# A change to a kernel

A Trainium2 kernel in raw Bass. Each change is traced through the code before it is run; then its result is given, and at the end why.

## The inputs

From the reference program:

~~~python
D_MODEL = 2048
BATCH = 1
SEQ = 256
DEPTH = 1
RMS_EPS = 1e-6
ROPE_THETA = 10000.0
MIX_WIDTH = D_MODEL
HG_WIDTH = MIX_WIDTH // 2
HG_DK = 128
HG_DV = 128
HG_HEADS = HG_WIDTH // HG_DV
HG_CHUNK = 64
NSA_WIDTH = MIX_WIDTH - HG_WIDTH
NSA_DH = 64
NSA_HEADS = NSA_WIDTH // NSA_DH
NSA_KV = 2
NSA_REP = NSA_HEADS // NSA_KV
CMP_LEN = 32
CMP_STRIDE = 16
CMP_HIDDEN = 256
SEL_LEN = 64
SEL_TOP = 16
WINDOW = 512
Q_BLOCK = 128
MEM_LEN = 256
X_HEADS = 4
X_DH = 128
D_FF = ((8 * D_MODEL // 3) + 255) // 256 * 256
IN_SIZES = (HG_HEADS * HG_DK, HG_HEADS * HG_DK, HG_WIDTH, HG_WIDTH,
            NSA_WIDTH,
            NSA_KV * NSA_DH, NSA_KV * NSA_DH,
            NSA_KV * NSA_DH, NSA_KV * NSA_DH,
            NSA_KV * NSA_DH, NSA_KV * NSA_DH,
            NSA_HEADS * 3)
D_IN = sum(IN_SIZES)
kernel_name = "hybrid_hgrn2_nsa_macaron_layer"
~~~

The reference program's inputs, by name, type and shape:

~~~text
x: float32 [1, 256, 2048]
mem: float32 [1, 256, 2048]
positions: int32 [1, 256]
ffn1_norm: float32 [1, 2048]
ffn1_w_gate: float32 [1, 2048, 5632]
ffn1_w_up: float32 [1, 2048, 5632]
ffn1_w_down: float32 [1, 5632, 2048]
mix_norm: float32 [1, 2048]
w_in: float32 [1, 2048, 5936]
hgrn_lb_logits: float32 [2, 1024]
hgrn_out_norm: float32 [1, 1024]
nsa_cmp_pe: float32 [1, 32, 64]
nsa_cmp_k_w1: float32 [1, 2048, 256]
nsa_cmp_k_w2: float32 [1, 256, 64]
nsa_cmp_v_w1: float32 [1, 2048, 256]
nsa_cmp_v_w2: float32 [1, 256, 64]
w_out: float32 [1, 2048, 2048]
xattn_norm: float32 [1, 2048]
mem_norm: float32 [1, 2048]
xattn_wq: float32 [1, 2048, 512]
xattn_wk: float32 [1, 2048, 512]
xattn_wv: float32 [1, 2048, 512]
xattn_wo: float32 [1, 512, 2048]
ffn2_norm: float32 [1, 2048]
ffn2_w_gate: float32 [1, 2048, 5632]
ffn2_w_up: float32 [1, 2048, 5632]
ffn2_w_down: float32 [1, 5632, 2048]
final_norm: float32 [2048]
~~~

## The kernel

This version passes the check below. Parts that the changes do not touch are left out, as marked.

~~~python
from contextlib import ExitStack
import concourse.bass as bass
from concourse import mybir
P = 128
F32 = mybir.dt.float32
F32R = mybir.dt.float32r
I32 = mybir.dt.int32
U8 = mybir.dt.uint8
ALU = mybir.AluOpType
ACT = mybir.ActivationFunctionType
AX_X = mybir.AxisListType.X
D = 2048
SEQ = 256
NT = SEQ // P
MEM = 256
EPS = 1e-6
D_FF = 5632
HG_HEADS, HG_D = 8, 128
HG_W = HG_HEADS * HG_D
NSA_HEADS, NSA_KV, DH = 16, 2, 64
REP = NSA_HEADS // NSA_KV
CMP_LEN, CMP_STRIDE, CMP_HIDDEN = 32, 16, 256
N_CMP = (SEQ - CMP_LEN) // CMP_STRIDE + 1
CPAD = 16
X_HEADS, X_DH = 4, 128
D_IN = 4 * HG_W + NSA_HEADS * DH + 6 * NSA_KV * DH + NSA_HEADS * 3
C_NSA = 4 * HG_W
C_KV = NSA_HEADS * DH
# ... lines 29 to 37 left out
NW = 512
KT_U = 2
SLOTS = 4
KD = D // P
KF = D_FF // P
U_G = KD // KT_U
U_D = KF // KT_U
FF_CHUNKS = D_FF // NW
D_CHUNKS = D // NW
IN_GROUPS = ([(C_NSA + C_KV, NW), (C_NSA + C_KV + NW, D_IN - C_NSA - C_KV - NW),
# ... lines 48 to 56 left out
OUT_ORDER = ([(n, j) for n in (0, 1) for j in (4, 5)] + [(n, j) for n in (0, 1) for j in (6, 7)]
             + [(n, j) for n in (2, 3) for j in (4, 5, 6, 7)])
OUT_NSA = len(OUT_ORDER)
# ... lines 60 to 62 left out
U_OUT = U_IN + len(MID)
FILL_ROPE, FILL_ROPED, FILL_Q, FILL_K, FILL_CMP = 1, 2, 2, 2, U_G
FILL_HID, FILL_KV, FILL_SC, FILL_PC = 2, 2, 2, 4
_LEFT = (len(MID) - 4 * U_G - 8 * FILL_ROPE - FILL_ROPED - FILL_Q - FILL_K - FILL_CMP - FILL_HID - FILL_KV - FILL_SC
         - FILL_PC)
SLOTS_U, SLOTS_ALL = 32, 36
ITEM_UNITS = [_LEFT * (i + 1) // SLOTS_U - _LEFT * i // SLOTS_U for i in range(SLOTS_U)]
HG_STEPS = 3 + 2 * 7
HG_FILL = (0, 1, 2, 4, 7, 10, 13, 16)
assert U_IN + 4 * U_G + 8 * FILL_ROPE + FILL_ROPED + FILL_Q + FILL_K == U_CMP
U_MEMK = U_OUT + U_G * D_CHUNKS
U_XQ = U_MEMK + U_G
# ... lines 75 to 83 stand in the diff
assert len(XO_GATE) == U_XOG * D_CHUNKS + 2
U_DN2 = U_GU2 + 2 * U_G * FF_CHUNKS
U_END = U_DN2 + U_D * D_CHUNKS
B_H1 = 0
B_MIXN = B_H1 + FF_CHUNKS
# ... lines 89 to 93 left out
V_F1, V_MIX, V_XA, V_MEM, V_F2, V_LB, V_PE, V_HG = 0, 16, 32, 48, 64, 80, 96, 112
V_ROWS = 120
# ... lines 96 to 98 left out
CB = 32
N_IN = 5
def layer_program(nc, a, c, out):
    with ExitStack() as ctx:
        def sem(name):
            return ctx.enter_context(nc.semaphore(name))
# ... lines 105 to 116 left out
        xT_hi = put("xT_hi", [P, KD, SEQ], F32R)
        xT_lo = put("xT_lo", [P, KD, SEQ], F32R)
        xt_end = at[0]
        w_raw_at = at[0]
        w_raw = put("w_raw", [P, SLOTS, KT_U, NW], F32)
        w_hi = put("w_hi", [P, SLOTS, KT_U, NW], F32R)
        w_lo = put("w_lo", [P, SLOTS, KT_U, NW], F32R)
# ... lines 124 to 132 left out
        ident = put("ident", [P, P], F32)
# ... lines 134 to 140 left out
        vec = put("vec", [P, V_ROWS], F32)
# ... lines 142 to 162 left out
        xt_raw = place("xt_raw", [P, KD, SEQ], 0)
        warm_up = place("warm_up", [P, P], 16384)
        z_qf = place("z_qf", [P, NT, 2 * HG_W], 0)
# ... lines 166 to 193 left out
        xt = at_xT
# ... lines 195 to 224 left out
        psum = ctx.enter_context(nc.psum_tensor("psum", [P, 8, 512], F32))
# ... lines 226 to 229 left out
        hturn = [psum[:, 4 + 2 * b:6 + 2 * b, :].rearrange("p b (k t) -> p (b k) t", t=SEQ) for b in range(2)]
        w_loaded = [sem(f"w_loaded{i}") for i in range(SLOTS)]
        w_hi_ready = sem("w_hi_ready")
        w_lo_ready = sem("w_lo_ready")
# ... lines 234 to 240 left out
        xt_loaded = [sem(f"xt_loaded{i}") for i in range(U_G)]
# ... lines 242 to 246 left out
        memt_lo = sem("memt_lo")
        xs_hi = sem("xs_hi")
        xs_lo = sem("xs_lo")
# ... lines 250 to 262 left out
        z_ready = sem("z_ready")
# ... lines 264 to 287 left out
        s_taken = sem("s_taken")
# ... lines 289 to 293 left out
        o_hi = sem("o_hi")
        o_taken = sem("o_taken")
        x_part = sem("x_part")
        x_parted = sem("x_parted")
        f_turned = sem("f_turned")
# ... lines 299 to 304 stand in the diff
        hq_turned = sem("hq_turned")
        hq_taken = sem("hq_taken")
        kf_ready = sem("kf_ready")
        dg_done = sem("dg_done")
        dg_taken = sem("dg_taken")
        qk_ready = sem("qk_ready")
        lv_done = sem("lv_done")
# ... lines 312 to 318 left out
        ho_done = sem("ho_done")
# ... lines 320 to 350 left out
        def cols(w, j, c0, width):
            return w[KT_U * P * j:KT_U * P * (j + 1), c0:c0 + width].rearrange("(k p) n -> p k n", p=P)
        def dyn_cols(w, j, chunk):
            return w[KT_U * P * j:KT_U * P * (j + 1), bass.ts(chunk, NW)].rearrange("(k p) n -> p k n", p=P)
        @block.sync
        def _(sp):
            def load(u, slot, src, first=False):
                if not first:
                    sp.wait_ge(w_lo_ready, u - (SLOTS - 1))
                sp.dma_start(w_raw[:, slot, :, 0:src.shape[2]], src).then_inc(w_loaded[slot], 16)
            def load_mem(i):
                sp.dma_start(mem_x[i % 2][:], a["mem"][:, i * NW:(i + 1) * NW].rearrange("(t p) n -> p t n", p=P))\
                  .then_inc(mem_loaded[i % 2], 16)
            def load_memt(i):
                sp.dma_start(memt_raw[i % 2][:], a["memt"][4 * P * i:4 * P * (i + 1), :].rearrange("(k p) t -> p k t", p=P))\
                  .then_inc(memt_loaded[i % 2], 16)
            def load_xt(j):
                sp.dma_start(xt_raw[:, KT_U * j:KT_U * j + KT_U, :],
                             a["xt"][KT_U * P * j:KT_U * P * (j + 1), :].rearrange("(k p) t -> p k t", p=P))\
                  .then_inc(xt_loaded[j], 16)
            def gate_up(u0, wg, wu, k0):
# ... lines 372 to 378 stand in the diff
                    if not k0 and k in X_AT:
                        n = X_AT.index(k)
                        sp.dma_start(x[:, :, n * NW:(n + 1) * NW],
                                     a["x"][:, n * NW:(n + 1) * NW].rearrange("(t p) n -> p t n", p=P))\
                          .then_inc(x_loaded[n], 16)
                with sp.Fori(1, FF_CHUNKS) as ch:
                    for k, w in enumerate((wg, wu)):
                        for j in range(U_G):
                            kk = U_G * k + j
                            load(u0 + 2 * U_G * ch + kk, (u0 + kk) % SLOTS, dyn_cols(w, j, ch))
            def down(u0, w):
                for n in range(D_CHUNKS):
                    for j in range(U_D):
                        u = u0 + U_D * n + j
# ... lines 393 to 395 left out
                        if u in (U_DN1 + 20, U_DN1 + 21):
                            sp.wait_ge(mem_sq, u - U_DN1 - 19)
                            load_mem(u - U_DN1 - 18)
                        load(u, u % SLOTS, cols(w, j, n * NW, NW))
            sp.dma_start(vec[:], a["vec"]).then_inc(vec_loaded, 16)
            gate_up(U_GU1, a["g1"], a["u1"], 0)
            down(U_DN1, a["d1"])
            for i, (g, j) in enumerate(MID):
                if i == 2 * U_G:
                    sp.wait_ge(z_ready, 1)
                    sp.dma_start(lvl_f32[:], c["lvl_mask"]).then_inc(mask_loaded, 16)
                src = cols(a["cw1"], j, 0, NW) if g == CMP else cols(a["w_in"], j, *IN_GROUPS[g])
                load(U_IN + i, (U_IN + i) % SLOTS, src)
            for i, (n, j) in enumerate(OUT_ORDER):
                u = U_OUT + i
                if i == OUT_NSA + SLOTS:
# ... lines 412 to 423 stand in the diff
                load(u, u % SLOTS, cols(a["g2"], j, 0, NW) if n == GATE2 else cols(a["wo"], j, n * NW, NW))
            gate_up(U_GU2, a["g2"], a["u2"], 2)
            sp.wait_ge(xo_lo, 2)
            sp.dma_start(fnorm[:], a["fn"].rearrange("(o n) -> o n", o=1).broadcast_to([P, D]))\
              .then_inc(fn_loaded, 16)
            down(U_DN2, a["d2"])
            for t in range(NT):
                rows = slice(t * P, (t + 1) * P)
                sp.wait_ge(out_ready, 2 * t + 1)
                sp.dma_start(out[rows, 0:C_ACT], x[:, t, 0:C_ACT]).then_inc(stored, 16)
                if t == 0:
                    sp.wait_ge(out_scaled, 1)
                    sp.dma_start(out[rows, C_ACT:D - NW], x[:, t, C_ACT:D - NW]).then_inc(stored, 16)
                sp.wait_ge(out_ready, 2 * t + 2)
                sp.dma_start(out[rows, D - NW:], hb[:, t, :]).then_inc(stored, 16)
            sp.wait_ge(stored, 16 * 6)
        @block.scalar
        def _(act):
# ... lines 442 to 446 left out
            def split(u, slot, turn_no, first=False):
                act.wait_ge(w_loaded[slot], 16 * turn_no)
                if not first:
                    act.wait_ge(unit_done, u - (SLOTS - 1))
                nc.scalar.activation(w_hi[:, slot], w_raw[:, slot], ACT.Copy).then_inc(w_hi_ready, 1)
# ... lines 452 to 455 left out
            def fill(n):
                for _ in range(n):
                    step(U_IN + mid[0])
                    mid[0] += 1
            def take(b, pos, dst, kt, scale=None, junk=None):
                act.wait_ge(turned, b + 1)
                if scale is None:
                    nc.scalar.activation(dst[:, kt:kt + 4, :] if isinstance(kt, int) else dst[:, bass.ts(kt[0], 4), :],
                                         turn[pos], ACT.Copy).then_inc(turn_hi, 1)
                    return
                for j in range(4):
                    last = nc.scalar.activation(dst[:, kt + j, :], turn[pos][:, j, :], ACT.Copy,
                                                scale=vec[:, scale + j:scale + j + 1])
# ... lines 469 to 491 left out
            def split_cols(dst, kt, src, k0, scale, done, count=4):
                for j in range(count):
                    last = nc.scalar.activation(dst[:, kt + j, :], src[:, k0 + j, :], ACT.Copy,
                                                scale=vec[:, scale + j:scale + j + 1])
                last.then_inc(done, 1)
            def split_x(j):
                act.wait_ge(xt_loaded[j], 16)
                split_cols(xT_hi, KT_U * j, xt_raw, KT_U * j, V_F1 + KT_U * j, xs_hi, KT_U)
            def split_mem(n):
                act.wait_ge(memt_loaded[n % 2], 16 * (n // 2 + 1))
                split_cols(ffT_hi, MEM_T + 4 * n, memt_raw[n % 2], 0, V_MEM + 4 * n, memt_hi)
            def mem_squares(n):
                act.wait_ge(mem_loaded[n % 2], 16 * (n // 2 + 1))
                for t in range(NT):
                    last = nc.scalar.activation(sg[:, t, :], mem_x[n % 2][:, t, :], ACT.Square,
# ... lines 507 to 526 stand in the diff
                def body(ch, first):
                    for k in range(2 if first and base_c else 0, 2 * U_G):
                        u = u0 + 2 * U_G * ch + k
                        if first and k == 4 and b_x3 is not None:
                            take(b_x3, 0, xT_hi, 12, s_x3 + 12)
                        if first and not base_c and k < U_G - SLOTS:
                            split_x(SLOTS + k)
                        split(u + SLOTS, (u0 + k) % SLOTS, (u0 + k) // SLOTS + 2 + (2 * U_G // SLOTS) * ch)
                        if k == 4 and not first:
                            take(b_h - 1 + ch, 0, ffT_hi, (ch - 1,))
                        if first and base_c and k in (2, 3, 5):
# ... lines 538 to 542 left out
                        if first and not base_c:
                            if k == 10:
                                act.dma_start(ident[:], c["ident"]).then_inc(ident_loaded, 16)
# ... lines 546 to 551 left out
                        if k == (U_G - 1 if base_c or not first else U_G + 5):
                            act.wait_ge(unit_done, u0 + 2 * U_G * ch + U_G)
                            if first:
                                if base_c:
                                    act.wait_ge(h_ready, base_c)
                            else:
                                act.wait_ge(h_ready, base_c + ch)
# ... lines 559 to 561 left out
                            for t in range(NT):
                                last = nc.scalar.activation(sg[:, t, :], src[:, t, :], ACT.Silu,
                                                            scale=rstd[:, norm, t:t + 1])
# ... lines 565 to 701 left out
            def out_fill(n):
                for _ in range(n):
                    i = out_at[0]
                    out_at[0] += 1
                    step(U_OUT + i)
                    if i in (OUT_ORDER.index((0, 7)) + 2, OUT_ORDER.index((1, 7)) + 2):
                        c, u = OUT_ORDER[i - 2][0], U_OUT + i - 2
                        act.wait_ge(unit_done, u + 1)
                        nc.scalar.activation(out_nsa[c][:], pair[c][:], ACT.Copy).then_inc(x_part, 1)
# ... lines 711 to 715 left out
            def take_o(k):
                t, g = k // 2, k % 2
                act.wait_ge(pv_done, REP * (k + 1))
                nc.scalar.activation(nsa_hi[:, 4 * g:4 * g + 4, t * P:(t + 1) * P],
                                     psum[:, 7, :].rearrange("p (j s) -> p j s", s=P), ACT.Copy).then_inc(o_hi, 1)
            def take_pair(i):
# ... lines 722 to 724 left out
                nc.scalar.activation(probT[:, :, 0:2 * P], psum[:, 6, :].rearrange("p (x s) -> p x s", x=2),
                                     ACT.Copy).then_inc(pT_ready, 2)
# ... lines 727 to 745 left out
            nc.scalar.activation(att_x[:].rearrange("p h s -> p (h s)"),
                                 psum[:, 6:8, :].rearrange("p b n -> p (b n)"), ACT.Copy).then_inc(cross_taken, 1)
            out_fill(1)
            for t in range(NT):
                act.wait_ge(ho_done, t + 1)
# ... lines 751 to 756 left out
            out_fill(2)
            for m in range(2):
                take(B_MIX + m, m, mix_hi, 4 * m, V_HG + 4 * m)
            out_fill(1)
            for i, n in enumerate(OUT_COLS):
                for j in range(4):
                    out_fill(1)
                    if j == 3 and i:
                        take(B_XAN + i - 1, 0, xT_hi, 4 * OUT_COLS[i - 1], V_XA + 4 * OUT_COLS[i - 1])
                    if 4 * i + j in MEMT_AT:
                        split_mem(MEMT_AT.index(4 * i + j))
                if i < 2:
                    act.wait_ge(x_ready, 4 + i + 1)
# ... lines 770 to 775 stand in the diff
                if j == 3:
                    take(B_XAN + 3, 0, xT_hi, 4 * OUT_COLS[3], V_XA + 4 * OUT_COLS[3])
                if j == 6:
                    root(N_XA)
            for j in range(U_G):
                step(U_XQ + j)
                if j == 2:
                    act.wait_ge(turned, B_KX + 1)
                    nc.scalar.activation(kxT[:, 0:2, :], turn[0][:, 0:2, :], ACT.Copy).then_inc(turn_hi, 1)
# ... lines 785 to 787 left out
            nc.scalar.activation(qxT[:], turn[0], ACT.Copy).then_inc(qx_taken, 1)
            step(U_MEMV + 2)
            for h in range(X_HEADS):
                act.wait_ge(xm_ready, h + 1)
                for t in range(NT):
                    last = nc.scalar.activation(px[:, h, t, :], psum[:, 4 + h, t * MEM:(t + 1) * MEM], ACT.Exp,
                                                scale=X_DH ** -0.5, bias=xst[:, 0, h, t:t + 1],
# ... lines 795 to 805 left out
            nc.scalar.activation(vx[:, 1, :], pair[0][:, 1, :], ACT.Copy, scale=rstd[:, N_MEM, 1:2]).then_inc(vx_ready, 1)
# ... lines 807 to 829 left out
        def _(dve):
# ... lines 831 to 835 left out
            def split(u, slot):
                dve.wait_ge(w_hi_ready, u + 1)
                nc.vector.tensor_tensor(w_lo[:, slot], w_raw[:, slot], w_hi[:, slot].bitcast(F32), ALU.subtract)\
                  .then_inc(w_lo_ready, 1)
# ... lines 840 to 843 left out
            def fill(n):
                for _ in range(n):
                    g, j = MID[mid[0]]
                    u = U_IN + mid[0]
                    step(u)
                    mid[0] += 1
                    if g != CMP and j == U_G - 1:
                        c0, width = IN_GROUPS[g]
                        dst, d0 = ((z_n, c0 - C_NSA) if c0 >= C_NSA else
                                   (z_ig, c0 - 2 * HG_W) if c0 >= 2 * HG_W else (z_qf, c0))
                        dve.wait_ge(unit_done, u + 1)
                        for t in range(NT):
                            last = nc.vector.tensor_scalar(dst[:, t, d0:d0 + width], pair[g % 2][:, t, 0:width],
                                                           rstd[:, N_MIX, t:t + 1], None, ALU.mult)
                        last.then_inc(z_ready, 1)
            def take(b, pos, lo, klo, hi, khi, scale=None):
                dve.wait_ge(turn_hi, b + 1)
                if scale is None:
# ... lines 862 to 864 left out
                    nc.vector.tensor_tensor(lo_v, turn[pos], hi_v.bitcast(F32), ALU.subtract).then_inc(turn_lo, 1)
# ... lines 866 to 886 left out
            def split_x(j):
                dve.wait_ge(xs_hi, j + 1)
                k = KT_U * j
                split_cols(xT_lo, k, xt_raw, k, xT_hi, k, V_F1 + k, xs_lo, KT_U)
            def split_mem(n):
                dve.wait_ge(memt_hi, n + 1)
                split_cols(ffT_lo, MEM_T + 4 * n, memt_raw[n % 2], 0, ffT_hi, MEM_T + 4 * n, V_MEM + 4 * n, memt_lo)
            def lower_bound_args():
# ... lines 895 to 897 left out
                nc.vector.tensor_tensor(lb_w[:, 1, :], l1, lb_w[:, 4, :], ALU.subtract).then_inc(lb_exp, 1)
# ... lines 899 to 904 left out
            def trig_angles():
# ... lines 906 to 913 left out
                for part, (src, dst) in zip((PI_A, PI_B, PI_C), ((a0, a1), (a1, a2), (a2, a1))):
                    link(nc.vector.scalar_tensor_tensor(out=dst, in0=a3, scalar=-part, in1=src,
                                                        op0=ALU.mult, op1=ALU.add))
                link(nc.vector.tensor_scalar(a1, a1, 3.14159, -3.14159, ALU.min, ALU.max))
                link(nc.vector.scalar_tensor_tensor(out=a2, in0=a1, scalar=-1.0, in1=a1, op0=ALU.mult, op1=ALU.min))
# ... lines 919 to 938 stand in the diff
                def body(ch, first):
                    for k in range(2 if first and base_c else 0, 2 * U_G):
                        u = u0 + 2 * U_G * ch + k
                        if first and k == 4 and b_x3 is not None:
                            take(b_x3, 0, xT_lo, 12, xT_hi, 12, s_x3 + 12)
                        if first and not base_c and k < U_G - SLOTS:
                            split_x(SLOTS + k)
                        split(u + SLOTS, (u0 + k) % SLOTS)
                        if first and k == (5 if base_c else 12):
                            variance(norm, sq)
                            inverse(norm)
                        if k == 4 and not first:
                            take(b_h - 1 + ch, 0, ffT_lo, (ch - 1,), ffT_hi, (ch - 1,))
                    dve.wait_ge(unit_done, u + 1)
                    dve.wait_ge(gate_ready, base_c + 1 + ch)
                    if not first or b_h:
# ... lines 955 to 969 left out
            def ffn_down(u0, b_h, b_x, s_x):
                for n in range(D_CHUNKS):
# ... lines 972 to 995 left out
                    dve.wait_ge(unit_done, u0 + U_D * (n + 1))
# ... lines 997 to 1119 left out
            def out_fill(n):
                for _ in range(n):
                    i = out_at[0]
                    out_at[0] += 1
                    step(U_OUT + i)
# ... lines 1125 to 1205 left out
            for t in range(NT):
# ... lines 1207 to 1209 left out
                nc.vector.tensor_scalar(hst[:, 1, t], hst[:, 0, t], 1.0 / HG_D, EPS, ALU.mult, ALU.add).then_inc(ho_var, 1)
# ... lines 1211 to 1221 left out
            out_fill(2)
            for m in range(2):
                take(B_MIX + m, m, mix_lo, 4 * m, mix_hi, 4 * m, V_HG + 4 * m)
            out_fill(1)
            for i, n in enumerate(OUT_COLS):
                for j in range(4):
                    if j == 3:
                        if n < 2:
                            dve.wait_ge(x_parted, n + 1)
                        dve.wait_ge(unit_done, U_OUT + OUT_NSA + 4 * i + 4)
                        residual(pair[n % 2], n, 1.0)
                    out_fill(1)
                    if j == 3 and i:
                        take(B_XAN + i - 1, 0, xT_lo, 4 * OUT_COLS[i - 1], xT_hi, 4 * OUT_COLS[i - 1],
                             V_XA + 4 * OUT_COLS[i - 1])
                    if 4 * i + j in MEMT_AT:
# ... lines 1238 to 1243 stand in the diff
                    variance(N_XA, 12)
                    inverse(N_XA)
            dve.wait_ge(unit_done, U_MEMK + U_G)
            for t in range(NT):
                last = nc.vector.tensor_scalar(hb[:, t, :], pair[0][:, t, :], rstd[:, N_MEM, t:t + 1], None, ALU.mult)
# ... lines 1249 to 1279 left out
            for i in range(2):
                dve.wait_ge(xo_hi, i + 1)
                nc.vector.tensor_tensor(ffT_lo[:, OX + 2 * i:OX + 2 * i + 2, :], turn[0][:, 2 * i:2 * i + 2, :],
                                        ffT_hi[:, OX + 2 * i:OX + 2 * i + 2, :].bitcast(F32),
                                        ALU.subtract).then_inc(xo_lo, 1)
# ... lines 1285 to 1325 left out
        def _(pool):
# ... lines 1327 to 1336 left out
            pool.wait_ge(hq_turned, 2)
            pool.wait_ge(tot_ready, 2 * len(LEVELS) - 2)
            for i, (r0, r1, c0, c1) in enumerate(((CB, 2 * CB, 0, CB), (3 * CB, P, 2 * CB, 3 * CB), (2 * CB, P, 0, 2 * CB))):
                if i:
                    pool.wait_ge(att_zeroed, i)
                nc.gpsimd.memset(att[r0:r1, :, :, c0:c1].rearrange("p h t s -> p (h t) s"), 0.0).then_inc(att_zeroed, 1)
            pool.wait_ge(att_zeroed, 3)
            for c in range(2):
                pool.wait_ge(x_part, c + 1)
# ... lines 1346 to 1365 stand in the diff
                        for n, (act_t, w) in enumerate(passes):
                            mm = nc.tensor.matmul(dst[:, t, 0:width], act_t, w[:, slot, kk, 0:width],
                                                  start=(first and kk == 0 and n == 0),
                                                  stop=(last and kk == KT_U - 1 and n == 2))
                mm.then_inc(unit_done, 1)
            def half_unit(u, k0, dst, t, last):
                if t == 0:
                    pe.wait_ge(w_lo_ready, u + 1)
                ts = slice(t * P, (t + 1) * P)
                for kk in range(KT_U):
                    passes = ((ffT_hi[:, k0 + kk, ts], w_hi), (ffT_hi[:, k0 + kk, ts], w_lo), (ffT_lo[:, k0 + kk, ts], w_hi))
                    for n, (act_t, w) in enumerate(passes):
                        mm = nc.tensor.matmul(dst[:, t, :], act_t, w[:, u % SLOTS, kk, :], start=False,
                                              stop=(last and kk == KT_U - 1 and n == 2))
                if last:
                    mm.then_inc(fin_done, 1)
            def batch(b, pos, src, wait_taken=True):
                if wait_taken:
                    pe.wait_ge(turn_lo, b)
                for j in range(4):
                    for t in range(NT):
                        tr = nc.tensor.transpose(turn[pos][:, j, t * P:(t + 1) * P], src(j, t), ident[:])
                tr.then_inc(turned, 1)
            def x_tiles(n):
                return lambda j, t: x[:, t, (4 * n + j) * P:(4 * n + j + 1) * P]
            pe.wait_ge(warm_set, 1)
            for i in range(WARM):
                nc.tensor.matmul(turn[1][:, 3, P:SEQ], warm_up[:], warm_up[:], start=True, stop=True)
            def ffn_up(u0, b_x, b_h, b_x3, free_b, base_c):
# ... lines 1395 to 1401 stand in the diff
                                pe.wait_ge(turn_lo, b_x + j // 2 + 1)
                        if not first:
                            if k == 0:
                                pe.wait_ge(gate_ready, base_c + ch)
                            if k == U_G:
                                pe.wait_ge(h_ready, base_c + ch)
                        elif b_x is not None and k == U_G:
                            pe.wait_ge(*free_b)
                        elif k == 2 * U_G - 1:
# ... lines 1411 to 1417 stand in the diff
                                batch(b_h - 1 + ch, 0, lambda j, t: hb[:, t, j * P:(j + 1) * P], False)
                            elif b_x3 is not None:
                                pe.wait_ge(x_ready, 12)
                                batch(b_x3, 0, x_tiles(3))
                body(0, True)
                with pe.Fori(1, FF_CHUNKS) as ch:
                    body(ch, False)
            def ffn_down(u0, b_h, b_x, base_c, xr):
                for n in range(D_CHUNKS):
                    for k in range(U_D):
                        if n == 0 and k == 0:
                            pe.wait_ge(gate_ready, base_c + FF_CHUNKS)
                        if n == 1 and k == 0:
                            pe.wait_ge(h_ready, base_c + FF_CHUNKS)
# ... lines 1432 to 1440 left out
                        if k == 3:
                            if n == 0:
                                pe.wait_ge(h_ready, base_c + FF_CHUNKS)
# ... lines 1444 to 1450 left out
            def fill(n):
                for _ in range(n):
                    g, j = MID[mid[0]]
                    u = U_IN + mid[0]
                    mid[0] += 1
                    if g == CMP:
                        if j == 0:
                            pe.wait_ge(z_ready, 5)
                        pe.wait_ge(w_lo_ready, u + 1)
                        for kk in range(KT_U):
                            for n_, (tok, w) in enumerate(((blk_hi, w_hi), (blk_hi, w_lo), (blk_lo, w_hi))):
                                mm = nc.tensor.matmul(psum[0:66, 0, :], tok[:, 2 * j + kk, :], w[:, u % SLOTS, kk, :],
                                                      start=(j == 0 and kk == 0 and n_ == 0),
                                                      stop=(j == U_G - 1 and kk == KT_U - 1 and n_ == 2))
                        mm.then_inc(unit_done, 1)
                        continue
                    if j == 0:
                        if g < 2:
                            pe.wait_ge(x_ready, 3 + g)
                        else:
                            pe.wait_ge(z_ready, g - 1)
                        if g == 6:
                            pe.wait_ge(hid_ready, 1)
                    if g == 0 and j % 2 == 0:
                        pe.wait_ge(turn_lo, B_MIXN + j // 2 + 1)
                    unit(u, u % SLOTS, xT_hi, 2 * j, xT_lo, 2 * j, pair[g % 2], IN_GROUPS[g][1],
                         j == 0, j == U_G - 1)
# ... lines 1478 to 1483 left out
            for b in range(2):
                for j in range(4):
                    for t in range(NT):
                        tr = nc.tensor.transpose(turn[b][:, j, t * P:(t + 1) * P],
                                                 z_n[:, t, (4 * b + j) * P:(4 * b + j + 1) * P], ident[:])
                tr.then_inc(q_turned, 1)
            fill(FILL_Q)
            pe.wait_ge(q_taken, 1)
            for b in range(2):
                for g in range(NSA_KV):
                    for t in range(NT):
                        k0 = C_KV + 256 * (b + 1) + g * DH
                        for half in range(2):
                            mm = nc.tensor.matmul(turn[0][half * DH:(half + 1) * DH, 2 * b + g, t * P:(t + 1) * P],
                                                  z_n[:, t, k0:k0 + DH], ident[:], start=True, stop=True)
            mm.then_inc(k_turned, 1)
            pe.wait_ge(q_taken, 2)
            for xk in range(2):
                for g in range(NSA_KV):
                    for t in range(NT):
                        for par in range(2):
                            c0 = (2 * xk + g) * P + t * (P // 2)
                            k0 = C_KV + xk * 128 + g * DH
                            mm = nc.tensor.matmul(psum[par * DH:(par + 1) * DH, 6, c0:c0 + P // 2],
                                                  z_n[:, t, k0:k0 + DH], ident[:, par::2], start=True, stop=True)
            mm.then_inc(tok_turned, 1)
# ... lines 1510 to 1515 left out
            for k in range(2):
                tr = nc.tensor.transpose(psum[:, 4, k * 64:(k + 1) * 64], hid[0:64, k * P:(k + 1) * P], ident[0:64, 0:64])
            tr.then_inc(hid_turned, 1)
            fill(FILL_KV)
# ... lines 1520 to 1524 left out
            for g in range(NSA_KV):
                for k in range(2):
                    mm = nc.tensor.matmul(psum[0:REP * N_CMP, 5, 64 + g * DH:64 + (g + 1) * DH], hid_rep[:, k, g, :],
                                          w2[:, 1, k, :], start=(k == 0), stop=(k == 1))
            mm.then_inc(kvc_done, 1)
            fill(FILL_SC)
            pe.wait_ge(kvc_ready, 1)
            for t in range(NT):
                for h in range(NSA_HEADS):
                    r = slice((h % 2) * DH, (h % 2 + 1) * DH)
                    c0 = (t * REP + h // 2) * N_CMP
# ... lines 1536 to 1542 stand in the diff
                    n_rows = REP * N_CMP
                    tr = nc.tensor.transpose(psum[0:n_rows, 6, (2 * t + g) * P:(2 * t + g + 1) * P],
                                             pc[:, t, g * n_rows:(g + 1) * n_rows], ident[:])
            tr.then_inc(pc_turned, 1)
            def scores(i):
                t, h0 = i // 8, 2 * (i % 8)
                w = P if t == 0 else 2 * P
                if i:
                    pe.wait_ge(s_taken, i)
                for hh in range(2):
                    h = h0 + hh
                    r = slice((h % 2) * DH, (h % 2 + 1) * DH)
                    for b in range(2):
                        mm = nc.tensor.matmul(psum[:, 4 + hh, b * w:(b + 1) * w], qT[r, h // 2, t * P:(t + 1) * P],
                                              kT[r, b, h // REP, 0:w], start=True, stop=True)
                mm.then_inc(s_done, 1)
            def turn_p(m):
# ... lines 1560 to 1566 left out
                for k in range(2 * w // P):
                    tr = nc.tensor.transpose(psum[:, 6, k * P:(k + 1) * P], prob[i % 3][:, hh, k * P:(k + 1) * P], ident[:])
                tr.then_inc(p_turned, 1)
            def turn_pair(i):
# ... lines 1571 to 1574 left out
                for c in range(4):
                    tr = nc.tensor.transpose(psum[:, 6, c * P:(c + 1) * P],
                                             prob[i % 3][:, c // 2, (c % 2) * P:(c % 2 + 1) * P], ident[:])
                tr.then_inc(p_turned, 2)
            def values(i):
# ... lines 1580 to 1584 left out
                if r == 0:
                    if k:
                        pe.wait_ge(o_taken, k)
# ... lines 1588 to 1591 left out
                for b in range(2):
                    for kk in range(nk):
                        for hh in range(2):
                            c0 = C_KV + 256 * (b + 1) + 128 + g * DH
                            mm = nc.tensor.matmul(psum[hh * DH:(hh + 1) * DH, 7, (r // 2) * P:(r // 2 + 1) * P],
                                                  z_n[:, kk, c0:c0 + DH],
# ... lines 1598 to 1621 stand in the diff
                    for b in range(4):
                        if b % 2 == 0:
                            pe.wait_ge(kf_ready, b // 2 + 1)
                        for hh in range(2):
                            for t in range(NT):
                                for j in range(P // CB):
                                    h, r0 = 2 * b + hh, t * P + j * CB
                                    c0 = (2 * (h % 4) + t) * CB
                                    mm = nc.tensor.matmul(psum[j * CB:(j + 1) * CB, 4 + b // 2, c0:c0 + CB],
                                                          kgT[:, h, r0:r0 + CB], qfT[:, h, r0:r0 + CB],
                                                          start=True, stop=True)
                        if b % 2:
                            mm.then_inc(dg_done, 1)
# ... lines 1635 to 1642 left out
                for hh in range(4):
                    h = 4 * half + hh
                    for t in range(NT):
                        if m < CB:
                            for j in range(P // CB):
                                r0, c0 = t * P + j * CB, (2 * hh + t) * (CB // 2)
                                q_late = qfT[:, h, r0:r0 + CB].rearrange("p (b x m) -> p b x m", x=2, m=m)[:, :, 1, :]
                                mm = nc.tensor.matmul(
# ... lines 1651 to 1653 left out
                        for s in range(P // (2 * m)):
                            p0, c0 = 2 * m * s, (2 * hh + t) * m
                            r0 = t * P + p0
                            mm = nc.tensor.matmul(psum[p0:p0 + m, 4 + n % 4, c0:c0 + m], kgT[:, h, r0:r0 + m],
                                                  qfT[:, h, r0 + m:r0 + 2 * m], start=True, stop=True)
                mm.then_inc(lv_done, 1)
            out_at = [0]
            def out_fill(n):
                for _ in range(n):
                    i = out_at[0]
                    c, j = OUT_ORDER[i]
                    u = U_OUT + i
                    out_at[0] += 1
                    if i < OUT_NSA:
                        if j % 2 == 0:
                            pe.wait_ge(o_taken, 3 if j == 4 else 4)
                            if c >= 2 and j == 4:
                                pe.wait_ge(x_part, c - 1)
                            if c < 2 and j == 4:
                                pe.wait_ge(z_ready, len(IN_GROUPS) - 1 + c)
                        unit(u, u % SLOTS, nsa_hi, 2 * (j - 4), nsa_lo[j // 6], 2 * (j % 2), pair[c % 2], NW,
                             j == 4, c < 2 and j == 7)
                        continue
                    if j == 0 and c < 2:
                        pe.wait_ge(x_ready, 4 + c + 1)
                    if c == OUT_COLS[0] and j % 2 == 0:
                        pe.wait_ge(turn_lo, B_MIX + j // 2 + 1)
                    unit(u, u % SLOTS, mix_hi, 2 * j, mix_lo, 2 * j, pair[c % 2], NW, c < 2 and j == 0, j == 3)
            def slot(q):
                if q < SLOTS_U:
                    fill(ITEM_UNITS[q])
                else:
                    out_fill(1)
            for i in range(18):
# ... lines 1688 to 1692 left out
                        values(i - 3)
                slot(2 * i)
                if i >= 10:
                    turn_p(2 * i - 4)
                    values(i - 3)
# ... lines 1698 to 1707 stand in the diff
            for h in range(HG_HEADS):
                mm = nc.tensor.matmul(psum[:, 6 + h // 4, (h % 4) * P:(h % 4 + 1) * P], kgT[:, h, 0:P],
                                      qfT[:, h, P:SEQ], start=True, stop=True)
            mm.then_inc(cross_done, 1)
            out_fill(1)
# ... lines 1713 to 1715 left out
            for t in range(NT):
                if t:
                    pe.wait_ge(cross_taken, 1)
                for h in range(HG_HEADS):
                    dst = psum[:, 4 + 2 * t + h // 4, (h % 4) * P:(h % 4 + 1) * P]
                    vs = slice(h * HG_D, (h + 1) * HG_D)
                    mm = nc.tensor.matmul(dst, att[:, h, t, :], z_ig[:, t, vs], start=True, stop=(t == 0))
                    if t == 1:
                        mm = nc.tensor.matmul(dst, att_x[:, h, :], z_ig[:, 0, vs], start=False, stop=True)
                mm.then_inc(ho_done, 1)
# ... lines 1726 to 1738 left out
            for j in range(U_G):
                if j % 2 == 0:
                    pe.wait_ge(memt_lo, j // 2 + 1)
# ... lines 1742 to 1762 left out
            for h in range(X_HEADS):
                for t in range(NT):
                    tr = nc.tensor.transpose(turn[0][:, h, t * P:(t + 1) * P], qx[:, t, h * X_DH:(h + 1) * X_DH], ident[:])
            tr.then_inc(qx_turned, 1)
            value_unit(2)
            pe.wait_ge(qx_taken, 1)
            for h in range(X_HEADS):
                for t in range(NT):
                    mm = nc.tensor.matmul(psum[:, 4 + h, t * MEM:(t + 1) * MEM], qxT[:, h, t * P:(t + 1) * P],
# ... lines 1772 to 1877 left out
~~~

## The check

Each version is built for the chip and then run in the instruction-level simulator with its race detector on. The run must end, and the outputs must be finite and agree with the reference within bounds. A version can fail by a data race, a semaphore race, a deadlock, NaN or inf, wrong values, a read of memory that it has not written, or a refusal by the build. The simulator fills memory that was never written with NaN and refuses most reads of bytes that still belong to an earlier tile.

## Change 1, to the kernel above

~~~diff
--- before.py
+++ after.py
@@ -75,9 +75,10 @@
 U_MEMV = U_XQ + U_G
 U_XO = U_MEMV + U_G
 U_XOG = X_HEADS // KT_U
-MEMT_AT = (7, 9, 13, 15)
+MEMT_AT = (7, 9, 15)
 X_AT, X_SQ = (6, 8, 9, 10), (5, 7, 9, 11)
-WARM = 11
+WARM = 16
+FIRST = 2
 U_GU2 = U_XO + U_XOG * D_CHUNKS
 GATE2 = -2
 XO_GATE = ((0, 0), (0, 1), (1, 0), (1, 1), (2, 0), (2, 1), (GATE2, 0), (GATE2, 1), (3, 0), (3, 1))
@@ -299,6 +300,8 @@
         f_sig = sem("f_sig")
         warm = sem("warm")
         warm_set = sem("warm_set")
+        xt_first = [sem(f"xt_first{i}") for i in range(KT_U)]
+        w_first = sem("w_first")
         first_hi = sem("first_hi")
         first_lo = sem("first_lo")
         f_late = sem("f_late")
@@ -372,7 +375,12 @@
                 for k in range(k0, 2 * U_G):
                     w, j = (wg, wu)[k // U_G], k % U_G
                     u = u0 + k
-                    if u < U_G:
+                    if u == 0:
+                        for i in range(KT_U):
+                            sp.dma_start(xt_raw[:, i, :], a["xt"][P * i:P * (i + 1), :]).then_inc(xt_first[i], 16)
+                            sp.dma_start(w_raw[:, 0, i, :], wg[P * i:P * (i + 1), 0:NW])\
+                              .then_inc(w_loaded[0] if i else w_first, 16)
+                    elif u < U_G:
                         load_xt(u)
                     if u:
                         load(u, u % SLOTS, cols(w, j, 0, NW), first=u < SLOTS)
@@ -412,12 +420,12 @@
                     sp.wait_ge(unit_done, U_OUT + OUT_NSA)
                     load_memt(0)
                     load_memt(1)
-                if i in (OUT_NSA + 14, OUT_NSA + 15):
-                    sp.wait_ge(memt_lo, i - OUT_NSA - 13)
-                    load_memt(i - OUT_NSA - 12)
                 load(u, u % SLOTS, cols(a["w_out"], j, n * NW, NW))
             for u0, w in ((U_MEMK, a["wk"]), (U_XQ, a["wq"]), (U_MEMV, a["wv"])):
                 for j in range(U_G):
+                    if u0 == U_MEMK and j in (0, 2):
+                        sp.wait_ge(memt_lo, j // 2 + 1)
+                        load_memt(j // 2 + 2)
                     load(u0 + j, (u0 + j) % SLOTS, cols(w, j, 0, NW))
             for i, (n, j) in enumerate(XO_GATE):
                 u = U_XO + i
@@ -507,20 +515,25 @@
                                                 accum_out=ss[:, N_MEM, t, n:n + 1])
                 last.then_inc(mem_sq, 1)
                 act.wait_ge(mem_sq, n + 1)
-            act.dma_start(w_raw[:, 0], cols(a["g1"], 0, 0, NW)).then_inc(w_loaded[0], 16)
             act.wait_ge(warm, 1)
             nc.scalar.activation(std[:, N_F1, :], std[:, N_F1, :], ACT.Copy)
             act.wait_ge(vec_loaded, 16)
-            act.wait_ge(xt_loaded[0], 16)
-            for k in range(KT_U):
-                mm = nc.scalar.activation(xT_hi[:, k, :], xt_raw[:, k, :], ACT.Copy, scale=vec[:, V_F1 + k:V_F1 + k + 1])
-                if k == KT_U - 1:
-                    mm.then_inc(xs_hi, 1)
-                if k == 0:
-                    act.wait_ge(w_loaded[0], 16)
-                nc.scalar.activation(w_hi[:, 0, k, :], w_raw[:, 0, k, :], ACT.Copy)\
-                  .then_inc(first_hi if k == 0 else w_hi_ready, 1)
-            for j in range(1, SLOTS):
+            for j in range(FIRST):
+                for k in range(KT_U):
+                    if j == 0:
+                        act.wait_ge(xt_first[k], 16)
+                    elif k == 0:
+                        act.wait_ge(xt_loaded[j], 16)
+                    kt, last = KT_U * j + k, k == KT_U - 1
+                    nc.scalar.activation(xT_hi[:, kt, :], xt_raw[:, kt, :], ACT.Copy,
+                                         scale=vec[:, V_F1 + kt:V_F1 + kt + 1]).then_inc(xs_hi if last else first_hi, 1)
+                    if j == 0:
+                        act.wait_ge(w_loaded[0] if k else w_first, 16)
+                    elif k == 0:
+                        act.wait_ge(w_loaded[j], 16)
+                    nc.scalar.activation(w_hi[:, j, k, :], w_raw[:, j, k, :], ACT.Copy)\
+                      .then_inc(w_hi_ready if last else first_hi, 1)
+            for j in range(FIRST, SLOTS):
                 split_x(j)
                 split(j, j, 1, first=True)
             def ffn_up(u0, norm, b_h, b_x3, s_x3, base_c, base_x):
@@ -770,6 +783,8 @@
                     squares(x, N_XA, n)
             for j in range(U_G):
                 step(U_MEMK + j)
+                if j == 2:
+                    split_mem(3)
                 if j in (1, 5):
                     act.wait_ge(x_ready, 7 + j // 4)
                     squares(x, N_XA, OUT_COLS[2 + j // 4])
@@ -919,20 +934,24 @@
                 nc.vector.tensor_scalar(a2, a2, TWO_PI / 4, None, ALU.add).then_inc(trig_args, 1)
             nc.vector.memset(warm_up[:], 0.0).then_inc(warm_set, 1)
             nc.vector.memset(std[:, N_F1, :], 0.0).then_inc(warm, 1)
-            for k in range(KT_U):
-                if k == 0:
-                    dve.wait_ge(first_hi, 1)
-                else:
-                    dve.wait_ge(xs_hi, 1)
-                last = nc.vector.scalar_tensor_tensor(
-                    out=xT_lo[:, k, :], in0=xt_raw[:, k, :], scalar=vec[:, V_F1 + k:V_F1 + k + 1],
-                    in1=xT_hi[:, k, :].bitcast(F32), op0=ALU.mult, op1=ALU.subtract)
-                if k == KT_U - 1:
-                    last.then_inc(xs_lo, 1)
-                    dve.wait_ge(w_hi_ready, 1)
-                nc.vector.tensor_tensor(w_lo[:, 0, k, :], w_raw[:, 0, k, :], w_hi[:, 0, k, :].bitcast(F32), ALU.subtract)\
-                  .then_inc(first_lo if k == 0 else w_lo_ready, 1)
-            for j in range(1, SLOTS):
+            for j in range(FIRST):
+                for k in range(KT_U):
+                    kt, last = KT_U * j + k, k == KT_U - 1
+                    if last:
+                        dve.wait_ge(xs_hi, j + 1)
+                    else:
+                        dve.wait_ge(first_hi, 2 * j + 1)
+                    lo = nc.vector.scalar_tensor_tensor(
+                        out=xT_lo[:, kt, :], in0=xt_raw[:, kt, :], scalar=vec[:, V_F1 + kt:V_F1 + kt + 1],
+                        in1=xT_hi[:, kt, :].bitcast(F32), op0=ALU.mult, op1=ALU.subtract)
+                    if last:
+                        lo.then_inc(xs_lo, 1)
+                        dve.wait_ge(w_hi_ready, j + 1)
+                    else:
+                        dve.wait_ge(first_hi, 2 * j + 2)
+                    nc.vector.tensor_tensor(w_lo[:, j, k, :], w_raw[:, j, k, :], w_hi[:, j, k, :].bitcast(F32), ALU.subtract)\
+                      .then_inc(w_lo_ready if last else first_lo, 1)
+            for j in range(FIRST, SLOTS):
                 split_x(j)
                 split(j, j)
             def ffn_up(u0, norm, b_h, b_x3, s_x3, base_c, sq):
@@ -1238,6 +1257,8 @@
                         split_mem(MEMT_AT.index(4 * i + j))
             for j in range(U_G):
                 step(U_MEMK + j)
+                if j == 2:
+                    split_mem(3)
                 if j == 3:
                     take(B_XAN + 3, 0, xT_lo, 4 * OUT_COLS[3], xT_hi, 4 * OUT_COLS[3], V_XA + 4 * OUT_COLS[3])
                 if j == 6:
@@ -1346,20 +1367,20 @@
                 if c:
                     pool.wait_ge(x_parted, 1)
                 else:
-                    pool.wait_ge(lv_done, 2 * N_IN + 2)
+                    pool.wait_ge(ho_done, 1)
                 xc = x[:, :, c * NW:(c + 1) * NW]
                 nc.gpsimd.tensor_tensor(xc, out_nsa[c][:], xc, ALU.add).then_inc(x_parted, 1)
         @block.tensor
         def _(pe):
             def unit(u, slot, hi, khi, lo, klo, dst, width, first, last, by_tile=False):
                 if by_tile:
-                    pe.wait_ge(first_lo, 1)
+                    pe.wait_ge(first_lo, u + 1)
                 else:
                     pe.wait_ge(w_lo_ready, u + 1)
                 for kk in range(KT_U):
                     if by_tile and kk:
-                        pe.wait_ge(xs_lo, 1)
-                        pe.wait_ge(w_lo_ready, 1)
+                        pe.wait_ge(xs_lo, u + 1)
+                        pe.wait_ge(w_lo_ready, u + 1)
                     for t in range(NT):
                         ts = slice(t * P, (t + 1) * P)
                         passes = ((hi[:, khi + kk, ts], w_hi), (hi[:, khi + kk, ts], w_lo), (lo[:, klo + kk, ts], w_hi))
@@ -1395,7 +1416,7 @@
                 def body(ch, first):
                     for k in range(2 if first and base_c else 0, 2 * U_G):
                         g, j = k // U_G, k % U_G
-                        if first and 0 < k < U_G and b_x is None:
+                        if first and FIRST <= k < U_G and b_x is None:
                             pe.wait_ge(xs_lo, j + 1)
                         if first and g == 0 and j % 2 == 0:
                             if b_x is not None:
@@ -1411,7 +1432,7 @@
                             pe.wait_ge(ident_loaded, 16)
                         unit(u0 + 2 * U_G * ch + k, (u0 + k) % SLOTS, xT_hi, 2 * j, xT_lo, 2 * j,
                              gate2 if first and base_c and g == 0 else pair[g], NW, j == 0, j == U_G - 1,
-                             by_tile=first and not base_c and k == 0)
+                             by_tile=first and not base_c and k < FIRST)
                         if k == 3:
                             if not first:
                                 pe.wait_ge(h_ready, base_c + ch)
@@ -1536,7 +1557,9 @@
                     mm = nc.tensor.matmul(psum[:, 6 + h % 2, c0:c0 + N_CMP], qT[r, h // 2, t * P:(t + 1) * P],
                                           kcT[r, (h // REP) * CPAD:(h // REP) * CPAD + N_CMP], start=True, stop=True)
                 mm.then_inc(sc_done, 1)
-            fill(FILL_PC)
+                if t == 0:
+                    fill(1)
+            fill(FILL_PC - 1)
             for t in range(NT):
                 pe.wait_ge(pc_ready, t + 1)
                 for g in range(NSA_KV):
@@ -1598,24 +1621,24 @@
                                                   probT[:, hh, (b * nk + kk) * P:(b * nk + kk + 1) * P], start=False,
                                                   stop=(b == 1 and kk == nk - 1), skip_group_check=True)
                 mm.then_inc(pv_done, 2)
+            def turn_qf(b, col):
+                for j in range(4):
+                    for t in range(NT):
+                        c0 = col + (4 * b + j) * HG_D
+                        tr = nc.tensor.transpose(hturn[b][:, j, t * P:(t + 1) * P], z_qf[:, t, c0:c0 + HG_D], ident[:])
+                return tr
             hg_at = [0]
             def recurrence_step():
                 k = hg_at[0]
                 hg_at[0] += 1
                 if k == 0:
-                    pe.wait_ge(z_ready, len(IN_GROUPS))
-                if k < 2:
+                    pe.wait_ge(o_taken, 4)
+                    turn_qf(1, HG_W).then_inc(f_turned, 1)
+                    return
+                if k == 1:
                     for b in range(2):
-                        if k == 1:
-                            pe.wait_ge(f_sig, b + 1)
-                        if k == 0 and b == 1:
-                            pe.wait_ge(o_taken, 4)
-                        for j in range(4):
-                            for t in range(NT):
-                                c0 = (HG_W if k == 0 else 0) + (4 * b + j) * HG_D
-                                tr = nc.tensor.transpose(hturn[b][:, j, t * P:(t + 1) * P],
-                                                         z_qf[:, t, c0:c0 + HG_D], ident[:])
-                        tr.then_inc(f_turned if k == 0 else hq_turned, 1)
+                        pe.wait_ge(f_sig, b + 1)
+                        turn_qf(b, 0).then_inc(hq_turned, 1)
                     return
                 if k == 2:
                     pe.wait_ge(hq_taken, 2)
@@ -1698,10 +1721,14 @@
                 slot(2 * i + 1)
                 if i >= 10:
                     turn_p(2 * i - 3)
+            pe.wait_ge(z_ready, len(IN_GROUPS))
+            pe.wait_ge(s_taken, 16)
+            turn_qf(0, HG_W).then_inc(f_turned, 1)
             values(15)
+            out_fill(1)
             for k in range(HG_STEPS):
                 recurrence_step()
-                if k in HG_FILL:
+                if k in HG_FILL[1:]:
                     out_fill(1)
             pe.wait_ge(qk_ready, 2 * len(LEVELS) + 2)
             pe.wait_ge(lv_top, 2)
~~~

### Trace

1. The hunks in order.
- Constants: `MEMT_AT` loses 13, `WARM` goes 11 to 16, and `FIRST = 2` is new.
- Semaphores: `xt_first[0..1]` and `w_first`.
- sync, u == 0: `xt_raw` and `w_raw[:, 0]` arrive in two halves each.
- sync, memory loads: `load_memt(2)` and `load_memt(3)` move into the `U_MEMK` loop.
- scalar: its own DMA of unit 0 is gone, and units 0 and 1 are split by halves.
- scalar, `U_MEMK` loop: `split_mem(3)` at j == 2.
- vector: the matching halves, and `split_mem(3)`.
- gpsimd: the wait on `lv_done` becomes one on `ho_done`.
- tensor: `by_tile` for units 0 and 1, one fill unit between the two compressed-score groups, and `turn_qf(0, HG_W)` hoisted before `values(15)`, with one `out_fill` placed before step 0.

2. Who writes unit 0? On sync, i = 0 sends `xt_raw[:, 0]` to `xt_first[0]` and `w_raw[:, 0, 0]` to `w_first`. For i = 1 they go to `xt_first[1]` and `w_loaded[0]`. Each of the four DMAs has its own semaphore, at 16, so no count mixes two transfers. `if u:` still skips the ordinary load of unit 0, so `w_loaded[0]` holds 16 after turn 1. Unit 4 is `split(u + SLOTS, 0, 0 + 2)`, waiting for 32, and its load waits for `w_lo_ready` 1. The second `gate_up` has k0 = 2 and a large u0, so it never reaches the u == 0 branch. Rows `P * i` match the `(k p)` layout of `cols`.

3. Does anything lose its source when `xt_loaded[0]` stops counting? The printed waiters are `split_x(j)`, now with j from 2, and the new code with j = 1. Both are served by `load_xt(u)` for u = 1 to 7. The scalar engine still waits for `vec_loaded` before any scaled copy.

4. Counts of `first_hi`: j = 0 gives 1 (x half) and 2 (w half); j = 1 gives 3 and 4. The second halves give `xs_hi` 1, `w_hi_ready` 1, then `xs_hi` 2, `w_hi_ready` 2. The vector engine waits for `2 * j + 1`, `2 * j + 2`, `xs_hi` j + 1 and `w_hi_ready` j + 1, which are 1, 2, 1, 1 and then 3, 4, 2, 2. All increments come from one engine in that order. From j = 2, `split_x` waits for `xs_hi` 3 and `split` for `w_hi_ready` 3, which continue the counts.

5. On tensor, `first_lo` is 1 and 2, `w_lo_ready` 1 and 2, `xs_lo` 1 and 2. Unit u waits for `first_lo` u + 1 before kk = 0. The low x half of kk = 0 carries no increment, but it stands before the low w half on the vector queue, which the Trainium skill's PSUM page calls strict FIFO, and the wait between them is `first_hi` 2j + 2. For kk = 1 the waits are `xs_lo` u + 1 and `w_lo_ready` u + 1. The `FIRST <= k` test drops the outer wait for k = 1 only, and the inner one covers it. Slot 1 is reloaded (unit 5) after `w_lo_ready` 2, when both halves have been read.

6. `WARM` = 16 adds five matmuls into the same `turn[1][:, 3, P:SEQ]`, all with `start=True`, from the same zeroed `warm_up`. `xt_raw` takes 16 * 256 * 4 = 16384 bytes, and `warm_up` starts at 16384, so the new DMAs miss it.

7. Memory tiles: can sync and the splitters lock? `load_memt(2)` waits for `memt_lo` 1, from `split_mem(0)` at position 7, and `load_memt(3)` waits for 2, from position 9. The body of `step` is left out. If it works SLOTS ahead, as `ffn_up` does, position 9 needs units up to U_MEMK - 16 + 9 + 4 = U_MEMK - 3, loaded before sync meets either wait. Position 15 then needs unit U_MEMK + 3, which follows `load_memt(3)`, whose wait is already satisfiable. No cycle.

8. `split_mem(2)` at position 15 waits for `memt_loaded[0]` 32, and `split_mem(3)` for `memt_loaded[1]` 32. Buffer 0 is refilled after `memt_lo` 1 and buffer 1 after `memt_lo` 2. On tensor, unit U_MEMK + 6 waits for `memt_lo` 4. The splitters get there after `step(U_MEMK + 2)`, whose reuse of a slot asks for unit_done U_MEMK + 3. That needs unit U_MEMK + 2, gated by `memt_lo` 2 only. Both engines place the split before the j == 3 take, so their orders agree. What else shares `memt_raw` is in left-out lines.

9. gpsimd: `ho_done` 1 comes from the tensor queue after every `lv_done` increment, so the new wait is the later one. Can it close a cycle? `x_parted` is waited for by the vector engine in the `OUT_COLS` loop, after it has passed the `ho` work and the `B_MIX` takes. No printed step before `ho_done` 1 waits for `x_parted`. Writes of `x[:, :, 0:512]` only move later, and `residual` still waits for `x_parted` n + 1.

10. Compressed scores: `fill(1)` after t = 0 plus `fill(FILL_PC - 1)` keeps four units. Scores use banks 6 and 7; a fill unit uses a `pair` or bank 0. Among its possible gates are `w_lo_ready` u + 1, and for j == 0 a `z_ready` of an earlier group, which the vector engine gives in its fill of that group's last unit. Those fills stand before its share of `FILL_PC`, and weight splits lead by the slots. The `sc_done` increments remain one per t, and the t = 0 one comes before the fill.

11. Hoisted turn: `hturn[0]` is banks 4 and 5, where `scores` writes 4 + hh. `scores(i)` is gated by `s_taken` i, so count 16 means the sixteenth pair has been read, and the turn waits for 16. `z_ready` at its full count orders `z_qf`; all input units are filled by q = 31, before this line. `values(15)` writes bank 7 and `turn_p` bank 6, disjoint from 4 and 5.

12. `hturn[1]` is banks 6 and 7, and step 0 waits for `o_taken` 4 before touching them. `f_turned` still reaches 1 for b = 0 and 2 for b = 1. The columns in `turn_qf` are `col + (4 * b + j) * HG_D`, as before, and step 1 uses col 0 after `f_sig` b + 1.

13. `f_turned` 1 no longer implies that `values(15)` has finished. Could the consumer's output land on `probT` or `z_n` while that product reads them? The consumer's code and buffers are left out. If it follows `take_o(3)`, which waits for `pv_done` 32, the order holds. This cannot be settled from the printed lines.

14. The moved `out_fill(1)`: slots q = 32 to 35 took indices 0 to 3, so this is index 4, (0, 6), with j even and c = 0. It waits for `o_taken` 4, which comes from reading bank 7 after `values(15)`, not from `f_turned` 2. Its weight unit U_OUT + 4 was split by earlier steps under the lead of step 7. `HG_FILL[1:]` drops exactly the k = 0 fill, so the total is unchanged.

15. Weighing: every printed count matches and no cycle forms. The riskiest new access is `turn_qf(0, HG_W)` into banks 4 and 5 before `values(15)`, closed by `pe.wait_ge(s_taken, 16)`. The remaining risk is a shared buffer in left-out lines, a data race if present. The forecast is that the version passes.

Verdict before the run: it passes the check (chance of passing: 77 in 100).

### Result

The version passed the check.

## Why change 1 passed

A near version failed with a data race:

~~~text
RaceCondition: Single-core race (core 0)
WRITE(xT_hi_50) without proper synchronization with prior op READ(xT_hi_50) which is DVE instruction #7, but this WRITE is only synchronized with DVE instructions through #2.
[cut]
~~~

From that version to this one:

~~~diff
--- before.py
+++ after.py
@@ -535,7 +535,4 @@
                       .then_inc(w_hi_ready if last else first_hi, 1)
             for j in range(FIRST, SLOTS):
-                split_x(j)
-                split(j, j, 1, first=True)
-            for j in range(1, SLOTS):
                 split_x(j)
                 split(j, j, 1, first=True)
~~~

The easiest place to break is the scalar start-up, where units 0 and 1 are now split by halves. The old loop `for j in range(1, SLOTS)` must become `for j in range(FIRST, SLOTS)`, so that `xT_hi` and `w_hi` of units 1 to 3 are each written once.

The near version kept the old loop after the new one. Its `split_x(1)` writes `xT_hi` tiles 2 and 3, already written by the `FIRST` prologue, again after waiting only for `xt_loaded[1]`, which was already met. Nothing makes the scalar engine wait for the vector engine's reads.

The message fits. Counting vector instructions from 1, the two memsets are #1 and #2, unit 0 takes #3 to #6, and #7 is the `scalar_tensor_tensor` for `kt` = 2, which reads `xT_hi`. The scalar engine had waited only for `warm`, raised by #2, hence "only synchronized with DVE instructions through #2". The pair is likely the repeated write of tile 2 against that read. The rule, from the message, is that a write must be ordered after earlier reads of the same bytes on another engine.

With one loop from `FIRST`, no start-up tile is rewritten, so no such wait is owed. The counts also fit: unit 2 raises `xs_hi` and `w_hi_ready` to 3, which the vector engine's `split_x(2)` and `split(2, 2)` await.

The trace in hindsight. The forecast was right. Step 4 was the nearest to the deciding point: it followed `first_hi`, `xs_hi` and `w_hi_ready` through both units and let the `FIRST` loop continue at 3. It checked counts and never asked whether a tile is written twice, and step 15 ranked `turn_qf` as riskiest instead. Steps 7 and 14 rested on the left-out body of `step`, and step 13 left the consumer of `f_turned` open; the pass settles these for the simulator only. Step 5 leaned on strict FIFO for a low half without its own increment. The Trainium skill warns that the Vector DRAIN is no data-visibility fence, and the simulator pass does not show that order on a chip.

To carry over. When the first items of a loop move into a special prologue, check on every engine that the remaining loop starts after them and appears once, because a repeated write owes a wait on the other engine's readers that a write-once start-up never needed.
